# A change to a kernel

A Trainium2 kernel in Tile. Each change is traced through the code before it is run; then its result is given, and at the end why.

## The inputs

From the reference program:

~~~python
D_MODEL = 1024
BATCH = 1
SEQ = 1024
DEPTH = 2
GRID_W = 64
CTX_LEN = 256
HEAD_DIM = 64
ATTN_HEADS = 8
ATTN_KV_HEADS = 2
ATTN_GROUP = ATTN_HEADS // ATTN_KV_HEADS
ATTN_WIDTH = ATTN_HEADS * HEAD_DIM
KV_WIDTH = ATTN_KV_HEADS * HEAD_DIM
ATTN_SCALE = HEAD_DIM ** -0.5
Q_BLOCK = 128
ROPE_THETA = 10000.0
HYENA_WIDTH = 256
HYENA_ORDER = 2
SHORT_CONV = 3
FILTER_BANDS = 16
FILTER_EMB = 1 + 2 * FILTER_BANDS
FILTER_HIDDEN = 64
HYENA_TARGET = 1e-2
HYENA_FAST_DECAY_PCT = 0.3
HYENA_SLOW_DECAY_PCT = 1.5
HYENA_MIN_DECAY = math.log(HYENA_TARGET) / HYENA_SLOW_DECAY_PCT
HYENA_MAX_DECAY = math.log(HYENA_TARGET) / HYENA_FAST_DECAY_PCT
GLA_HEADS = 4
GLA_DK = 32
GLA_DV = 64
GLA_K_WIDTH = GLA_HEADS * GLA_DK
GLA_V_WIDTH = GLA_HEADS * GLA_DV
GLA_GATE_RANK = 16
GLA_GATE_TAU = 16.0
GLA_CHUNK = 64
MIX_WIDTH = ATTN_WIDTH + HYENA_WIDTH + GLA_V_WIDTH
FFN_HIDDEN = -(-8 * D_MODEL // (3 * 256)) * 256
N_MOD = 6
NORM_EPS = 1e-6
IN_WIDTH = sum(IN_SPLITS)
~~~

The reference program's inputs, by name, type and shape:

~~~text
x: float32 [1, 1024, 1024]
c: float32 [1, 1024]
ctx: float32 [1, 256, 1024]
c_ctx: float32 [1024]
ada_w: float32 [2, 1024, 6144]
ada_b: float32 [2, 6144]
norm1_g: float32 [2, 1024]
w_in: float32 [2, 1024, 2336]
q_norm_g: float32 [2, 64]
k_norm_g: float32 [2, 64]
hy_conv_w: float32 [2, 3, 768]
hy_conv_b: float32 [2, 768]
filt_w1: float32 [2, 33, 64]
filt_b1: float32 [2, 64]
filt_w2: float32 [2, 64, 64]
filt_b2: float32 [2, 64]
filt_w3: float32 [2, 64, 1024]
filt_freq: float32 [2, 64]
hy_bias: float32 [2, 2, 256]
gla_gate_w: float32 [2, 2, 16, 128]
gla_gate_b: float32 [2, 2, 128]
out_norm_g: float32 [2, 1024]
w_out: float32 [2, 1024, 1024]
norm2_g: float32 [2, 1024]
ffn_w1: float32 [2, 1024, 2816]
ffn_w3: float32 [2, 1024, 2816]
ffn_w2: float32 [2, 2816, 1024]
final_norm_g: float32 [1024]
~~~

## The kernel

This version passes the check below. Parts that the changes do not touch are left out, as marked.

~~~python
import math
from contextlib import ExitStack
import numpy as np
import concourse.bass as bass
import concourse.tile as tile
from concourse import mybir
F32 = mybir.dt.float32
F32R = mybir.dt.float32r
BF16 = mybir.dt.bfloat16
U32 = mybir.dt.uint32
AF = mybir.ActivationFunctionType
ALU = mybir.AluOpType
AX = mybir.AxisListType
P = 128
D = 1024
KC = D // P
NLAT, NCTX = 1024, 256
NTOK = NLAT + NCTX
BLK = [(0, 512), (512, 512), (1024, 256)]
DEPTH = 2
HID = 2816
NHC = HID // P
EPS = 1e-6
TWO_PI = 2.0 * math.pi
MAGIC = 1.5 * 2.0 ** 23
C_Q, C_K, C_V, C_HY, C_GQ, C_GK, C_GV, C_GR, C_GF = 0, 512, 640, 768, 1536, 1664, 1792, 2048, 2304
R_ADAB, R_N1, R_N2, R_CW, R_CB, R_HB, R_GB, R_ON, R_END = 0, 48, 56, 64, 82, 88, 92, 94, 102
def _round12(a):
    b = np.asarray(a, np.float32).view(np.uint32).astype(np.uint64)
    b = (b + 0x7FF + ((b >> 12) & 1)) & ~np.uint64(0xFFF)
    return b.astype(np.uint32).view(np.float32)
def _hilo(m):
    m = np.asarray(m, np.float64)
    hi = _round12(m.astype(np.float32))
    lo = _round12((m - hi).astype(np.float32))
    return hi, lo
def _pk(m):
    t, k = m.shape
    return np.stack([x.reshape(t // P, P, k).transpose(1, 0, 2).reshape(P, -1) for x in _hilo(m)])
# ... lines 40 to 55 left out
    def half(L):
        k, s = np.arange(L // 2), np.arange(L // 2)
        return np.cos(np.pi * (2 * k[None] + 1) * (2 * s[:, None] + 1) / (2 * L))
# ... lines 59 to 88 left out
OFF = {}
# ... lines 90 to 93 left out
DFT_W = _o
HYB = {1024: 6, 512: 4, 256: 8, "my": 6, "spec": 3, "t": 2}
class Builder:
    def __init__(self, tc, A, out, dbg=None):
        self.tc, self.nc, self.A, self.out = tc, tc.nc, A, out
        self.dbg = dbg or {}
        self.uid = 0
        self.epoch, self.sines = None, []
    def nm(self, s):
        self.uid += 1
        return f"{s}_{self.uid}"
    def dump(self, name, ap):
        if name in self.dbg:
            self.nc.sync.dma_start(out=self.dbg[name], in_=ap)
    def pool(self, name, bufs=1, **kw):
        return self.tc.tile_pool(name=self.nm(name), bufs=bufs, **kw)
    def t(self, pool, shape, dt, tag, bufs=None):
        kw = {} if bufs is None else {"bufs": bufs}
        return pool.tile(shape, dt, name=self.nm(tag), tag=tag, **kw)
    def ps(self, role=None):
        role = self.role if role is None else role
        if role is None:
            role = self.cyc[self.nps % len(self.cyc)]
            self.nps += 1
        banks = self.banks[role]
        self.turn[role] = (self.turn[role] + 1) % len(banks)
        return self.psum.tile([P, 512], F32, name=self.nm("ps"), tag=f"ps{banks[self.turn[role]]}", bufs=1)
    def roles(self, *banks):
        self.banks, self.turn = banks, [-1] * len(banks)
    def act_table(self, name):
        if self.epoch is not None:
            self.epoch.__exit__(None, None, None)
        ins = self.nc.scalar.preload_act_table_set(name)
        self.tc.keep_in_program_order(ins)
        for i in self.sines:
            self.tc.add_manual_dep(ins.ins, i.ins.name,
                                   mybir.DependencyInfo(mybir.DependencyClass.NoSync, mybir.DependencyReason.DATA), reason="sine")
        self.sines = []
        self.epoch = self.tc.issue_after(getattr(ins, "ins", ins))
        self.epoch.__enter__()
    def mm(self, out, w, x, start, stop):
        self.nc.tensor.matmul(out, w, x, start=start, stop=stop)
    def mm3(self, out, w, x, start, stop):
        self.mm(out, w[0], x[0], start, False)
        self.mm(out, w[0], x[1], False, False)
        self.mm(out, w[1], x[0], False, stop)
    def tr(self, out, in_, n=P):
        self.nc.tensor.transpose(out, in_, self.ident[:n, :n])
    def lo(self, eng, out, x, hi):
        eng.tensor_tensor(out=out, in0=x, in1=hi.bitcast(F32), op=ALU.subtract)
    def rsqrt(self, pool, v, n, tag, eps=None, bufs=2):
        nc = self.nc
        r = self.t(pool, [P, 512], F32, tag, bufs)[:, :n]
        w = self.t(pool, [P, 512], F32, tag, bufs)[:, :n]
        if eps is None:
# ... lines 149 to 151 left out
        nc.scalar.activation(r, r, AF.Exp, scale=-0.5)
# ... lines 153 to 156 left out
    def setup(self, es):
        nc, tc, A = self.nc, self.tc, self.A
        self.role, self.nps, self.cyc = None, 0, (0, 1, 2, 3)
        self.roles((0, 1), (2, 3), (4, 5), (6, 7))
        self.psum = es.enter_context(tc.tile_pool(name="psum", bufs=8, space=bass.MemoryType.PSUM))
        self.const = es.enter_context(tc.tile_pool(name="const", bufs=1, side="right"))
        self.dram = es.enter_context(tc.tile_pool(name="dram", bufs=1, space=bass.MemoryType.DRAM))
# ... lines 164 to 181 left out
        self.mod = [self.t(cp, [P, 48, 2], F32, f"mod{l}") for l in range(DEPTH)]
# ... lines 183 to 185 left out
        self.gk_d = self.t(d, [2, P, NTOK], F32, "gk_d")
        self.gv_d = self.t(d, [P, 10, 256], F32, "gv_d")
        self.gqk_d = self.t(d, [2, P, NTOK], F32, "gqk_d")
        self.gr_d = self.t(d, [2, P, NTOK], F32, "gr_d")
        self.v_d = self.t(d, [P, 10, P], F32, "v_d")
        self.qT_d = self.t(d, [4, P, NTOK], F32, "qT_d")
        self.kT_d = self.t(d, [P, NTOK], F32, "kT_d")
        self.y_d = self.t(d, [8, P, NTOK], F32, "y_d")
        self.h_d = self.t(d, [8, P, NTOK], F32, "h_d")
        self.sp_d = [self.t(d, [2, 2, P, 18, P], F32, f"sp_d{l}") for l in range(DEPTH)]
        self.spc_d = self.t(d, [2, 2, P, 6, P], F32, "spc_d")
        self.f2_d = self.t(d, [2, 64, NTOK], F32, "f2_d")
    def vectors(self, vp, silb, ahead):
        nc, A = self.nc, self.A
        for srcs in ((("c", None, 8), ("c_ctx", None, 8)),
                     (("filt_b1", None, 1), ("filt_b2", None, 1), ("filt_freq", None, 1),
                      ("hy_conv_w", R_CW, 18), ("hy_conv_b", R_CB, 6), ("hy_bias", R_HB, 4), ("gla_gate_b", R_GB, 2),
                      ("out_norm_g", R_ON, 8), ("final_norm_g", None, 8)),
                     (("ada_b", R_ADAB, 48), ("norm1_g", R_N1, 8), ("norm2_g", R_N2, 8))):
# ... lines 205 to 229 left out
    def ada_bias(self, l, part, c0, n):
        r = R_ADAB + part * 8 + c0 // P
        m = part * 8 + c0 // P
        return self.mod[l][:, m:m + n, :], self.vec[l][:, r:r + n].unsqueeze(2).to_broadcast([P, n, 2])
    def ada_raw(self, l, part, k, wp):
        raw = self.t(wp, [P, D], F32, "ada", 6)
        self.ada_last = self.nc.sync.dma_start(out=raw, in_=self.A["ada_w"][l, k * P:(k + 1) * P, part * D:(part + 1) * D])
        return raw
    def ada_pe(self, l, part, wp, silb, ahead=()):
        nc = self.nc
        ps = [self.ps(), self.ps()]
# ... lines 241 to 246 left out
        for i in range(2):
# ... lines 248 to 256 left out
            nc.vector.tensor_tensor(out=out, in0=sums, in1=bias, op=ALU.add)
    def ada_dve(self, l, part, half, wp):
        nc = self.nc
        acc = [self.t(wp, [P, 512], F32, "acc", 2) for w in range(2)]
# ... lines 261 to 270 left out
        def finish():
            ps = self.ps()
            for w in range(2):
                self.mm(ps[64 * w:64 * w + 64], self.ones[:, :64], acc[w], True, True)
            rows = self.t(wp, [P, 512], F32, "nacc", 1)[:65]
            nc.scalar.copy(rows, ps[:65])
            ps = self.ps()[:, :4 * 65].rearrange("p (m r) -> p m r", m=4)
            for m in range(4):
                self.tr(ps[:, m], rows[:, m * P:(m + 1) * P], 65)
            out, bias = self.ada_bias(l, part, c0, 4)
            nc.vector.tensor_tensor(out=out, in0=ps[:, :, 0:65:64], in1=bias, op=ALU.add)
        return finish
    def norm_scale(self, l, which):
        nc = self.nc
        sc = self.mod[l][:, (1 if which == 1 else 4) * 8:(1 if which == 1 else 4) * 8 + 8, :]
        g = self.vec[l][:, (R_N1 if which == 1 else R_N2):(R_N1 if which == 1 else R_N2) + 8]
        a = self.t(self.const, [P, 8, 2], F32, f"nsc{l}{which}")
        nc.vector.tensor_scalar(out=a, in0=sc, scalar1=-0.5, scalar2=-0.5, op0=ALU.mult, op1=ALU.add)
        nc.vector.tensor_tensor(out=a, in0=a, in1=g.unsqueeze(2).to_broadcast([P, 8, 2]), op=ALU.mult)
        return a
    def square(self, h, k, n, tp, acc):
        nc = self.nc
        if k == 0:
            acc = self.t(tp, [P, 512], F32, "nacc", 1)[:, :n]
            nc.scalar.activation(acc, h[:, k, :], AF.Square)
            return acc
        sq = self.t(tp, [P, 512], F32, "nsq", 2)[:, :n]
        nc.scalar.activation(sq, h[:, k, :], AF.Square)
        nc.vector.tensor_tensor(out=acc, in0=acc, in1=sq, op=ALU.add)
        if k < KC - 1:
            return acc
        m = n // P
        ps = self.ps(1)[:, :m]
        for j in range(m):
            self.mm(ps[:, j:j + 1], acc[:, j * P:(j + 1) * P], self.onesd[:, 0:1], True, True)
        return self.inv_rms(ps, m, tp)
    def inv_rms(self, ps, m, tp):
        nc = self.nc
        r = self.t(tp, [P, 4], F32, "nrs", 3)[:, :m]
        nc.vector.tensor_scalar(out=r, in0=ps, scalar1=EPS, scalar2=None, op0=ALU.add)
        nc.gpsimd.tensor_tensor(out=r, in0=r, in1=self.mh[:, :m], op=ALU.pow)
        return r
    def spread(self, r, n, tp):
        dg = self.t(tp, [P, 4, P], F32, "nsq", 2)[:, :n // P]
        for j in range(n // P):
            self.nc.vector.tensor_scalar(out=dg[:, j], in0=self.ident, scalar1=r[:, j:j + 1], scalar2=-2.0, op0=ALU.mult, op1=ALU.mult)
        ps = self.ps(1)[:, :n]
        self.mm(ps, self.ones, dg.rearrange("p j t -> p (j t)"), True, True)
        return ps
    def norm_u(self, h, u, scale, shift, r, tp, pool=(), tags=("s", "acc")):
        nc = self.nc
        n = h.shape[2]
        for k in range(KC):
# ... lines 324 to 329 left out
            else:
                nc.scalar.activation(hi, x, AF.Identity, bias=shift[:, k:k + 1])
                nc.vector.scalar_tensor_tensor(out=lo, in0=x, scalar=shift[:, k:k + 1], in1=hi.bitcast(F32),
                                               op0=ALU.add, op1=ALU.subtract)
    def load_w(self, src, n=P, wp=None, raws=None, lo_eng=None):
        nc = self.nc
        raw = self.t(raws or self.wp, [P, KC, P], F32, "raw", 1)
        nc.sync.dma_start(out=raw[:, :, :n], in_=src.rearrange("(k p) c -> p k c", p=P))
        if wp:
            hl = self.t(wp, [P, 2, KC, P], F32R, "hl", 1)
        else:
            self.nhl = 1 - self.nhl
            hl = self.hl[:, self.nhl * 2048:self.nhl * 2048 + 2048].rearrange("p (s k c) -> p s k c", s=2, k=KC)
        self.split(raw[:, :, :n], hl[:, 0, :, :n], hl[:, 1, :, :n], lo_eng)
        return hl
    def split(self, raw, hi, lo, lo_eng=None):
        self.nc.scalar.copy(hi, raw)
        self.lo(lo_eng or self.nc.gpsimd, lo, raw, hi)
    def load_h(self, hp, xp):
        nc, A = self.nc, self.A
        self.h = [self.t(hp, [P, KC, n], F32, f"h{b}") for b, (o, n) in enumerate(BLK)]
        def load(tci):
            src = A["x"][0, tci * P:(tci + 1) * P] if tci < 8 else A["ctx"][0, (tci - 8) * P:(tci - 7) * P]
            x = self.t(xp, [P, D], F32, "x", 4)
            nc.sync.dma_start(out=x, in_=src)
            return x
# ... lines 356 to 380 left out
    def sin_arg(self, pool, ps, b, fr, n):
# ... lines 382 to 392 left out
        return o
    def filter_mlp(self, fp, up):
        nc, A = self.nc, self.A
        w1 = self.t(fp, [33, P], F32, "fw1")
        w2 = self.t(fp, [P, P], F32, "fw2")
# ... lines 398 to 406 left out
        for o, m in BLK:
# ... lines 408 to 413 left out
            nc.sync.dma_start(out=self.f2_d.rearrange("l p t -> (l p) t")[:, o:o + m], in_=h2)
    def load_dft(self, hp):
        dft = self.t(hp, [P, 2, DFT_W], F32R, "dft", 1)
        for c0, c1 in ((0, OFF["n512"]), (OFF["n512"], DFT_W)):
            for s in range(2):
                self.nc.gpsimd.dma_start(out=dft[:, s, c0:c1], in_=self.A["c_dft"][s][:, c0:c1])
        return dft
    def filter_body(self, l, kinds, fp):
        nc, A = self.nc, self.A
        def pg():
            return self.t(fp, [P, 1024], F32, "pg", 4)
        X = self.t(fp, [P, NTOK], F32R, "X", 1)
# ... lines 426 to 519 left out
        spectra(*prev)
    def start(self, hp, sp, up, tp, u):
        nc = self.nc
        self.roles((0, 1), (2, 3, 4), (5,), (6, 7))
# ... lines 524 to 526 left out
        raws = []
        def ahead():
            yield next(x)
            for k in range(6):
                yield raws.append(self.ada_raw(0, 1, k, sp))
# ... lines 532 to 538 left out
        for _ in mlp:
# ... lines 540 to 556 left out
    def phase1(self, l):
        nc, A = self.nc, self.A
        last = l == DEPTH - 1
        W = A["w_in"][l]
        with ExitStack() as es:
# ... lines 562 to 565 left out
            if l == 0:
                up = es.enter_context(self.pool("u", reuse_waits="tile"))
                hp = self.hpool.__enter__()
                with self.pool("n1", reuse_waits="tile") as tp, self.pool("start") as sp:
                    self.start(hp, sp, up, tp, u)
            else:
# ... lines 572 to 578 left out
            if l:
                self.auxp.__exit__(None, None, None)
            fc = self.pool("filt", reuse_waits="tile")
            fp = fc.__enter__()
            self.roles((0, 1), (2, 3, 4), (5, 6, 7))
            self.nmy = 2
            self.filter_body(l, "l" if last else "lc", fp)
            self.cyc = (2,)
            tpc = self.pool("t1", 2, side="right", reuse_waits="tile")
            tp = tpc.__enter__()
            def fm(c0, blocks, evict, n=P, hl=None):
                hl = hl or self.load_w(W[:, c0:c0 + n], n)
                for b in blocks:
                    ps = self.ps()[:n, :BLK[b][1]]
                    for k in range(KC):
                        self.mm3(ps, (hl[:, 0, k, :n], hl[:, 1, k, :n]), (u[b][:, 0, k, :], u[b][:, 1, k, :]), k == 0, k == KC - 1)
                    evict(b, ps)
# ... lines 596 to 603 left out
                def ev(b, ps, x=x):
                    nc.scalar.copy(x[:, pos[b]:pos[b] + BLK[b][1]], ps)
# ... lines 606 to 621 left out
                def evr(b, ps, g=g, e=e):
                    o, n = BLK[b]
                    gb = g[:, o:o + n]
                    self.log_sigmoid(e[:, o:o + n], gb, ps)
                    nc.scalar.activation(gb, gb, AF.Exp)
                    nc.vector.tensor_tensor(out=gb, in0=ps, in1=gb, op=ALU.mult)
                fm(C_GR + m * P, latb, evr)
                nc.sync.dma_start(out=self.gr_d[m][:, :nl], in_=g[:, :nl])
            for i, (c, blocks, n, scale) in enumerate(((C_GQ, latb, nl, 32.0 ** -0.5), (C_GK, allb, NTOK, 1.0))):
                x = self.t(tp, [P, NTOK + 4], F32, "cx")
                def evqk(b, ps, x=x, scale=scale):
                    o, n = BLK[b]
                    nc.scalar.activation(x[:, o:o + n], ps, AF.Copy, scale=scale)
                hl = self.load_w(W[:, c:c + P], P)
                if i:
                    fc.__exit__(None, None, None)
                    self.w1 = es.enter_context(self.pool("w1", 1, reuse_waits="tile"))
                    gv = self.load_tm([W[:, C_GV:C_GV + 256], W[:, C_GF:C_GF + 32]], self.w1)
                fm(c, blocks, evqk, hl=hl)
# ... lines 641 to 643 left out
            tpc.__exit__(None, None, None)
            with self.pool("t1q", 2, reuse_waits="tile") as tp:
                with self.pool("t1g", 2, reuse_waits="tile") as tg:
                    self.gla_prep(l, last, gv, tg, u)
                self.atp = self.pool("attn", side="right", reuse_waits="tile")
                self.qkv(l, last, W, tp, u)
                ap = self.atp.__enter__()
# ... lines 651 to 659 left out
    def open_w(self):
        self.wpc = self.pool("wts", 1, reuse_waits="tile")
        self.wp = self.wpc.__enter__()
        self.hl = self.t(self.wp, [P, 2 * 2048], F32R, "hl", 1)
        self.nhl = 0
    def close_w(self):
        self.wpc.__exit__(None, None, None)
    def open_u0(self):
        self.u0p = self.pool("u0", 1, reuse_waits="tile")
        self.up0 = self.u0p.__enter__()
    def norm1(self, l, b, r, up):
        w = 0 if b < 2 else 1
        u = self.norm1_u[b] = self.t(up if b else self.up0, [P, 2, KC, BLK[b][1]], F32R, f"u{b}")
        self.norm_u(self.h[b], u, self.n1a[:, :, w], self.mod[l][:, 0:8, w], r, self.aux, (1, 3, 5, 7))
    def load_tm(self, srcs, wp=None):
        nc = self.nc
        hl, o, i = None, 0, 0
# ... lines 677 to 688 left out
    def tm(self, u, hl, n, tci):
        b, o = min(tci // 4, 2), (tci % 4) * P
        ps = self.ps()[:, :n]
        for k in range(KC):
            x = (u[b][:, 0, k, o:o + P], u[b][:, 1, k, o:o + P])
            self.mm(ps, x[0], hl[:, 0, k, :n], k == 0, False)
            self.mm(ps, x[0], hl[:, 1, k, :n], False, False)
            self.mm(ps, x[1], hl[:, 0, k, :n], False, k == KC - 1)
        return ps
    def log_sigmoid(self, e, out, ps, m=None, b=None):
        nc = self.nc
        nc.scalar.activation(e, ps, AF.Abs, bias=0.0 if b is None else b)
        nc.scalar.activation(e, e, AF.Exp, scale=-1.0)
        nc.scalar.activation(e, e, AF.Ln, bias=1.0)
        if b is None:
            nc.vector.scalar_tensor_tensor(out=out, in0=ps, scalar=0.0, in1=e, op0=ALU.min, op1=ALU.subtract)
        else:
            nc.vector.tensor_scalar(out=m, in0=ps, scalar1=b, scalar2=0.0, op0=ALU.add, op1=ALU.min)
            nc.vector.tensor_tensor(out=out, in0=m, in1=e, op=ALU.subtract)
    def gla_prep(self, l, last, gv, tp, u):
        nc, A = self.nc, self.A
        v = self.vec[l]
        hl, n = gv
# ... lines 712 to 739 left out
        for d in range(2):
# ... lines 741 to 746 left out
            G = self.t(tp, [P, NTOK], F32, "t5", 3)
# ... lines 748 to 763 left out
            E = self.t(tp, [P, NTOK], F32, "t5", 3)
# ... lines 765 to 770 left out
    def qkv(self, l, last, W, tp, u):
        nc, A = self.nc, self.A
# ... lines 773 to 807 left out
        def feature_major(xs, dst, c0):
            n = len(xs) * P
            ps = self.ps()[:, :n]
            for j, x in enumerate(xs):
                self.tr(ps[:, j * P:(j + 1) * P], x)
            f = self.t(tp, [P, 512], F32, "hf")[:, :n]
            nc.scalar.copy(f, ps)
            nc.scalar.dma_start(out=dst[:, c0 * P:c0 * P + n], in_=f)
        hl, n = self.load_tm([W[:, C_K:C_K + 256]])
        V = self.t(tp, [P, 10, P], F32, "V", 1)
# ... lines 818 to 838 left out
    def headnorm(self, tp, o, chunk, b0, n, l, v=None, gate=None, q=None):
# ... lines 840 to 867 left out
    def attn_q(self, ap, h, ops, b):
# ... lines 869 to 871 left out
        nt = n // P
        raw = self.t(self.ap0, [P, 512], F32, "qd", 3)[:, :n]
# ... lines 874 to 877 left out
        Z = self.zt[self.nz % 4]
# ... lines 879 to 882 left out
        kb = BLK if b < 2 else BLK[2:]
# ... lines 884 to 889 left out
        ps = self.ps(0)[:, :n]
# ... lines 891 to 894 left out
    def attn_o(self, ap, ops, b, Q):
# ... lines 896 to 898 left out
        X = self.ps(2)[:, :n]
        k0 = 0 if b < 2 else 8
        acc = [None, None]
# ... lines 902 to 922 left out
    def attention(self, l, last, ap, np_):
# ... lines 924 to 927 left out
        def queries(i):
            if i >= len(jobs):
                return None
            kvh, pr, b = jobs[i]
            if kvh not in ops:
                ops[kvh] = self.attn_kv(ap, kvh)
            return [self.attn_q(ap, kvh * 4 + pr * 2 + j, ops[kvh], b) for j in range(2)]
        Q = queries(0)
        yield
        for i, (kvh, pr, b) in enumerate(jobs):
# ... lines 938 to 940 left out
            Q = nxt
# ... lines 942 to 952 left out
            self.headnorm(np_, ot, kvh * 2 + pr, BLK[b][0], n, l, v=e)
    def hyena(self, l, last, hp, np_, dp):
        nc = self.nc
        self.nmy = self.hyb["my"]
        def load(n, t0, hf):
            z = self.t(hp, [P, n], F32, f"sg{n}", self.hyb[n])
            nc.sync.dma_start(out=z, in_=self.hy_d[hf][:, t0:t0 + n])
            return z
# ... lines 961 to 963 left out
        def job(kind, n, t0, hf):
            z = zs.pop(0) if zs else load(n, t0, hf)
            for order in range(2):
                yield from self.hyena_conv(l, kind, n, t0, order, hf, z, dft, hp)
            for o in range(0, n, 512):
                m = min(512, n - o)
                self.headnorm(np_, z[:, o:o + m], 4 + hf, t0 + o, m, l)
        for kind, n, t0 in [("l", NLAT, 0)] + ([] if last else [("c", NCTX, NLAT)]):
            jobs = [job(kind, n, t0, hf) for hf in range(2)]
            while jobs:
                jobs = [j for j in jobs if next(j, self) is not self]
    def halves(self, s, L, tile):
        nc = self.nc
        d, c = tile(L), tile(L)
        nc.gpsimd.tensor_tensor(out=c, in0=s[:, 0:L], in1=s[:, L:2 * L], op=ALU.add)
        nc.vector.tensor_tensor(out=d, in0=s[:, 0:L], in1=s[:, L:2 * L], op=ALU.subtract)
        return d, c
    def fold(self, f, d, L, cyc):
        nc = self.nc
        h = L // 2
        a, b = d[:, 0:h], d[:, h:L]
        if cyc:
            nc.vector.tensor_tensor(out=f[:, 0:h], in0=a, in1=b[:, ::-1], op=ALU.add)
            nc.vector.tensor_tensor(out=f[:, h:L], in0=a, in1=b[:, ::-1], op=ALU.subtract)
        else:
            nc.vector.tensor_tensor(out=f[:, 0:h], in0=a, in1=b[:, ::-1], op=ALU.subtract)
            nc.vector.tensor_tensor(out=f[:, h:L], in0=a[:, ::-1], in1=b, op=ALU.add)
    def mat(self, dft, nm, i, c0, w, cols):
        o = OFF[nm] + i * w + c0
        return dft[:, 0, o:o + cols], dft[:, 1, o:o + cols]
    def groups(self, levels):
        return [[x] for x in levels[:-2]] + [levels[-2:]]
    def transform(self, group, dft, hp):
        nc = self.nc
        chunks = [(L, j, f) for L, f in group for j in range(max(L, 256) // 256)]
# ... lines 999 to 1010 left out
        for c in range(0, len(chunks), 2):
# ... lines 1012 to 1022 left out
            yield [(L, k) for L, k, f in chunks[c:c + 2]], ps
    def hyena_conv(self, l, kind, n, t0, order, hf, z, dft, hp):
        nc = self.nc
        spec = (self.sp_d[l] if kind == "l" else self.spc_d)[order, hf]
        def sig(L):
            return self.t(hp, [P, L], F32, f"sg{L}", self.hyb[L])
# ... lines 1029 to 1117 left out
    def gla(self, l, last, gp, np_):
        nc, A = self.nc, self.A
# ... lines 1120 to 1130 left out
        for d in range(2):
            order = [8, 9] + list(range(8)) if d == 0 else [9, 8] + list(range(7, -1, -1))
            S = None
            for i, c in enumerate(order):
# ... lines 1135 to 1151 left out
                S = S2
# ... lines 1153 to 1195 left out
    def phase2(self, l):
        last = l == DEPTH - 1
        with ExitStack() as es:
            ap = es.enter_context(self.pool("attn1", side="right", reuse_waits="tile"))
            npa = es.enter_context(self.pool("hna", 2, side="right", reuse_waits="tile"))
            self.role = 3
            self.hyb = HYB
            self.roles((0, 1, 2), (3, 4), (5,), (6, 7))
            with (self.pool("hn", 1, side="right", reuse_waits="tile") as np_, self.pool("dft", 1, reuse_waits="tile") as dp,
                  self.pool("hy", 1, reuse_waits="tile") as hp):
                self.hyena(l, last, hp, np_, dp)
            self.open_w()
            np_ = es.enter_context(self.pool("hng", 2, side="right", reuse_waits="tile"))
            with self.pool("gla", 1, reuse_waits="tile") as gp:
                for _ in self.gla(l, last, gp, np_):
                    pass
# ... lines 1212 to 1217 left out
        self.cyc = (0,)
    def phase34(self, l):
        nc, A = self.nc, self.A
        last = l == DEPTH - 1
        blks = [0, 1] if last else [0, 1, 2]
        self.open_u0()
        self.auxp = self.pool("aux", 1, side="right", reuse_waits="tile")
        aux = self.aux = self.auxp.__enter__()
        self.hpool = self.pool("h", 1, side="right", reuse_waits="tile")
        hp = self.hpool.__enter__()
        self.h = [self.t(hp, [P, KC, n], F32, f"h{b}") for b, (o, n) in enumerate(BLK)]
        u, r, fin, a = {}, {}, None, None
        ada = [(l, part, i) for part in (4, 3) for i in range(2)] if l == 0 else []
        def norm2(b, up):
            w, n = 0 if b < 2 else 1, BLK[b][1]
            u[b] = self.t(up, [P, 2, KC, n], F32R, f"u{b}")
            self.norm_u(self.h[b], u[b], a[:, :, w], self.mod[l][:, 24:32, w], self.spread(r[b], n, aux), aux, (1, 3, 5, 7))
        def ada_next():
            nonlocal fin
            if fin:
                fin()
            fin = self.ada_dve(*ada.pop(0), aux) if ada else None
        ys = {}
        def mixed(b, yp, yr):
            o, n = BLK[b]
            for k in range(KC):
                raw = self.t(yr, [P, 512], F32, "yr", 4)[:, :n]
                ld = nc.sync.dma_start(out=raw, in_=self.y_d[k][:, o:o + n])
                y = self.t(yp, [P, 2, n], F32R, f"y{b}", 8)
                self.split(raw, y[:, 0], y[:, 1], nc.vector)
                ys[b, k] = y
            with self.tc.issue_after(ld.ins):
                for k in range(KC):
                    nc.sync.dma_start(out=self.h[b][:, k, :], in_=self.h_d[k][:, o:o + n])
        with self.pool("y", reuse_waits="tile") as yr:
            mixed(0, yr, yr)
            for m in self.w_out(l, [0], ys, yr):
                if m in (1, 5):
                    ada_next()
            yc = self.pool("y1", reuse_waits="tile")
            yp = yc.__enter__()
            for b in blks[1:]:
# ... lines 1260 to 1262 left out
                    self.act_table("silu_and_others")
                if m < 3:
                    ada_next()
                if m == (0 if last else 3):
                    a = self.norm_scale(l, 2)
                    for k in range(KC):
                        r[0] = self.square(self.h[0], k, BLK[0][1], aux, r.get(0))
                    norm2(0, self.up0)
            yc.__exit__(None, None, None)
        with ExitStack() as es:
            self.upc = self.pool("u", reuse_waits="tile")
            up = self.upc.__enter__()
            if last:
                es.push(self.upc)
            wp = es.enter_context(self.pool("w4", 1, reuse_waits="tile"))
            weights = {}
            def load(m):
                c = slice(m * P, (m + 1) * P)
                ws = []
                for i, src in enumerate((A["ffn_w1"], A["ffn_w3"])):
                    j = 2 * m + i
                    ws.append(self.load_w(src[l][:, c], wp=wp if j % 3 == 2 else None, raws=wp if i else None))
                weights[m] = ws
            load(0)
            for b in blks[1:]:
                for k in range(KC):
                    r[b] = self.square(self.h[b], k, BLK[b][1], aux, r.get(b))
                norm2(b, up)
            gp = es.enter_context(self.pool("g", 2, reuse_waits="tile"))
            fp = es.enter_context(self.pool("fin", 2, reuse_waits="tile")) if last else None
            if last:
                self.fdg = self.t(fp, [P, KC, P], F32, "fdg", 1)
                for k in range(KC):
                    nc.gpsimd.tensor_scalar(out=self.fdg[:, k], in0=self.ident, scalar1=self.fng[:, k:k + 1], scalar2=0.0, op0=ALU.mult, op1=ALU.add)
            nt = NLAT if last else NTOK
            if not last:
                ada = [(l, 5, i) for i in range(2) if l == 0] + [(l + 1, p, i) for p in range(6) for i in range(2)]
            ws, w2s, gs = {}, {}, {}
            self.norm1_u, norm1 = {}, None
            def hidden(m, b):
                o, n = BLK[b]
                p1, p3 = self.ps()[:, :n], self.ps()[:, :n]
                for ps, wt in zip((p1, p3), ws[m]):
                    for k in range(KC):
                        self.mm3(ps, (wt[:, 0, k], wt[:, 1, k]), (u[b][:, 0, k], u[b][:, 1, k]), k == 0, k == KC - 1)
                s = self.t(aux, [P, 512], F32, "s", 2)[:, :n]
                nc.scalar.activation(s, p1, AF.Silu)
                nc.vector.tensor_tensor(out=s, in0=p3, in1=s, op=ALU.mult)
                nc.scalar.copy(gs[m][:, 0, o:o + n], s)
                self.lo(nc.vector, gs[m][:, 1, o:o + n], s, gs[m][:, 0, o:o + n])
            for m0 in range(0, NHC, 2):
                end = m0 == NHC - 2
                for m in range(m0, m0 + 2):
                    if m not in weights:
                        load(m)
                    ws[m] = weights.pop(m)
                    gs[m] = self.t(gp, [P, 2, nt], F32R, "g")
                    raw = self.t(wp, [P, KC, P], F32, "raw", 1)
                    nc.sync.dma_start(out=raw.rearrange("p a b -> p (a b)"), in_=A["ffn_w2"][l][m * P:(m + 1) * P, :])
                    w2s[m] = self.t(wp, [P, 2, KC, P], F32R, "w2", 2)
                    self.split(raw, w2s[m][:, 0], w2s[m][:, 1])
                    for b in blks if m < NHC - 1 else ():
                        hidden(m, b)
                    for _ in range(m + 1 if m < 2 else 0):
                        ada_next()
                if end and not last:
                    self.n1a = self.norm_scale(l + 1, 1)
                rngs = [(b, 0, BLK[b][1]) for b in blks]
                if end and last:
                    rngs = [(0, 0, 512), (1, 0, 256), (1, 256, 256)]
                    hidden(NHC - 1, 0)
                    hidden(NHC - 1, 1)
                for b, s, n in rngs:
                    o = BLK[b][0] + s
                    w, r = 0 if b < 2 else 1, None
                    if end and not last:
                        hidden(NHC - 1, b)
                        if norm1:
                            self.norm1(l + 1, *norm1, up)
                    for k in range(KC):
                        ps = self.ps()[:, :n]
                        for m in (m0, m0 + 1):
                            self.mm3(ps, (w2s[m][:, 0, k], w2s[m][:, 1, k]), (gs[m][:, 0, o:o + n], gs[m][:, 1, o:o + n]),
                                     m == m0, m > m0)
                        h = self.h[b][:, k, s:s + n]
                        nc.vector.scalar_tensor_tensor(out=h, in0=ps, scalar=self.mod[l][:, 40 + k, w:w + 1], in1=h,
                                                       op0=ALU.mult, op1=ALU.add)
                        if end:
                            r = self.square(self.h[b][:, :, s:s + n], k, n, aux, r)
                    if end and last:
                        self.finish(b, s, n, r, fp)
                    elif end:
                        norm1 = b, self.spread(r, n, aux)
                for _ in range(2 if m0 < 8 else 1):
                    ada_next()
            if norm1:
                self.norm1(l + 1, *norm1, up)
        if last:
            self.hpool.__exit__(None, None, None)
            self.auxp.__exit__(None, None, None)
            self.u0p.__exit__(None, None, None)
            self.close_w()
    def w_out(self, l, blks, ys, yp):
        nc = self.nc
        for m in range(8):
            hl = self.load_w(self.A["w_out"][l][:, m * P:(m + 1) * P], raws=yp if m % 2 else None)
            for b in blks:
                n, w = BLK[b][1], 0 if b < 2 else 1
                ps = self.ps()[:, :n]
                for k in range(KC):
                    self.mm3(ps, (hl[:, 0, k], hl[:, 1, k]), (ys[b, k][:, 0], ys[b, k][:, 1]), k == 0, k == KC - 1)
                h = self.h[b][:, m, :]
                nc.vector.scalar_tensor_tensor(out=h, in0=ps, scalar=self.mod[l][:, 16 + m, w:w + 1], in1=h,
                                               op0=ALU.mult, op1=ALU.add)
            yield m
    def finish(self, b, s, n, r, tp):
        nc = self.nc
        o = BLK[b][0] + s
        for j in range(n // P):
            ot = self.t(tp, [P, D], F32, "ot")
            for g in range(2):
                ps = self.ps()
                for k in range(4):
                    self.mm(ps[:, k * P:(k + 1) * P], self.h[b][:, 4 * g + k, s + j * P:s + (j + 1) * P], self.fdg[:, 4 * g + k], True, True)
                if g:
                    nc.vector.tensor_scalar(out=ot[:, g * 512:(g + 1) * 512], in0=ps, scalar1=r[:, j:j + 1], scalar2=None, op0=ALU.mult)
                else:
                    nc.scalar.activation(ot[:, g * 512:(g + 1) * 512], ps, AF.Copy, scale=r[:, j:j + 1])
            nc.sync.dma_start(out=self.out[0, o + j * P:o + (j + 1) * P], in_=ot)
    def build(self):
        with ExitStack() as es:
            self.act_table("silu_and_others")
            self.setup(es)
            self.hpool = self.pool("h", 1, side="right")
            for l in range(DEPTH):
                self.phase1(l)
                self.phase2(l)
                self.phase34(l)
            self.epoch.__exit__(None, None, None)
_INS = ["x", "c", "ctx", "c_ctx", "ada_w", "ada_b", "norm1_g", "w_in", "q_norm_g", "k_norm_g", "hy_conv_w", "hy_conv_b",
        "filt_w1", "filt_b1", "filt_w2", "filt_b2", "filt_w3", "filt_freq", "hy_bias", "gla_gate_w", "gla_gate_b",
        "out_norm_g", "w_out", "norm2_g", "ffn_w1", "ffn_w3", "ffn_w2", "final_norm_g"]
def kernel(**inputs):
# ... lines 1406 to 1408 left out
    arrays, A = {}, {}
    data = {n: np.ascontiguousarray(inputs[n]) for n in _INS}
    data.update({n: np.ascontiguousarray(a) for n, a in _consts().items()})
    for n, a in data.items():
        arrays[f"in_{n}"] = a
        A[n] = nc.dram_tensor(f"in_{n}", a.shape, mybir.dt.from_np(a.dtype), kind="ExternalInput").ap()
    out = nc.dram_tensor("out_0", (1, NLAT, D), F32, kind="ExternalOutput").ap()
# ... lines 1416 to 1420 left out
~~~

## The check

Each version is built for the chip and then run in the instruction-level simulator with its race detector on. The run must end, and the outputs must be finite and agree with the reference within bounds. A version can fail by a data race, a semaphore race, a deadlock, NaN or inf, wrong values, a read of memory that it has not written, or a refusal by the build. The simulator fills memory that was never written with NaN and refuses most reads of bytes that still belong to an earlier tile. Tile gives a tile its slot at its first write; tiles of one tag take their slots in the order in which the code first writes them, while other ready work may be reordered; a deadlock over slots is found when the kernel is built.

## Change 1, to the kernel above

~~~diff
--- before.py
+++ after.py
@@ -131,12 +131,12 @@
         self.sines = []
         self.epoch = self.tc.issue_after(getattr(ins, "ins", ins))
         self.epoch.__enter__()
-    def mm(self, out, w, x, start, stop):
-        self.nc.tensor.matmul(out, w, x, start=start, stop=stop)
-    def mm3(self, out, w, x, start, stop):
-        self.mm(out, w[0], x[0], start, False)
-        self.mm(out, w[0], x[1], False, False)
-        self.mm(out, w[1], x[0], False, stop)
+    def mm(self, out, w, x, start, stop, **kw):
+        self.nc.tensor.matmul(out, w, x, start=start, stop=stop, **kw)
+    def mm3(self, out, w, x, start, stop, **kw):
+        self.mm(out, w[0], x[0], start, False, **kw)
+        self.mm(out, w[0], x[1], False, False, **kw)
+        self.mm(out, w[1], x[0], False, stop, **kw)
     def tr(self, out, in_, n=P):
         self.nc.tensor.transpose(out, in_, self.ident[:n, :n])
     def lo(self, eng, out, x, hi):
@@ -192,6 +192,7 @@
         self.kT_d = self.t(d, [P, NTOK], F32, "kT_d")
         self.y_d = self.t(d, [8, P, NTOK], F32, "y_d")
         self.h_d = self.t(d, [8, P, NTOK], F32, "h_d")
+        self.g_d = self.t(d, [NHC, P, NTOK], F32, "g_d")
         self.sp_d = [self.t(d, [2, 2, P, 18, P], F32, f"sp_d{l}") for l in range(DEPTH)]
         self.spc_d = self.t(d, [2, 2, P, 6, P], F32, "spc_d")
         self.f2_d = self.t(d, [2, 64, NTOK], F32, "f2_d")
@@ -1269,77 +1270,69 @@
                         r[0] = self.square(self.h[0], k, BLK[0][1], aux, r.get(0))
                     norm2(0, self.up0)
             yc.__exit__(None, None, None)
+        nt = NLAT if last else NTOK
+        usc = self.pool("us", 1, reuse_waits="tile")
+        us = usc.__enter__()
+        B = {n: self.t(us, [P, 2, 4, 512], F32R, n) for n in ("T3", "T4", "B22", "T1", "T2")}
+        B["B11"], B["B21"] = u[0][:, :, 0:4], u[0][:, :, 4:8]
+        if not last:
+            ada = [(l, 5, i) for i in range(2)] + [(l + 1, p, i) for p in range(6) for i in range(2)]
+        for b in blks[1:]:
+            for k in range(KC):
+                r[b] = self.square(self.h[b], k, BLK[b][1], aux, r.get(b))
+            if b == 2:
+                norm2(2, us)
+            else:
+                self.norm_sums(B, a[:, :, 0], self.mod[l][:, 24:32, 0], self.spread(r[0], 512, aux), self.spread(r[1], 512, aux), aux)
+        self.hpool.__exit__(None, None, None)
+        with self.pool("up", 1, side="right", reuse_waits="tile") as wp:
+            self.up(l, B, u.get(2), wp, ada_next, 0 if last else 14)
+        usc.__exit__(None, None, None)
+        self.roles((6, 7, 0, 1, 2, 3), (4, 5))
+        self.cyc = (0,)
         with ExitStack() as es:
-            self.upc = self.pool("u", reuse_waits="tile")
-            up = self.upc.__enter__()
-            if last:
-                es.push(self.upc)
-            wp = es.enter_context(self.pool("w4", 1, reuse_waits="tile"))
-            weights = {}
-            def load(m):
-                c = slice(m * P, (m + 1) * P)
-                ws = []
-                for i, src in enumerate((A["ffn_w1"], A["ffn_w3"])):
-                    j = 2 * m + i
-                    ws.append(self.load_w(src[l][:, c], wp=wp if j % 3 == 2 else None, raws=wp if i else None))
-                weights[m] = ws
-            load(0)
-            for b in blks[1:]:
+            if not last:
+                self.upc = self.pool("u", reuse_waits="tile")
+                up = self.upc.__enter__()
+            self.hpool = self.pool("h", 1, reuse_waits="tile")
+            hp = self.hpool.__enter__()
+            self.h = [self.t(hp, [P, KC, n], F32, f"h{b}") for b, (o, n) in enumerate(BLK)]
+            for b in blks:
+                o, n = BLK[b]
                 for k in range(KC):
-                    r[b] = self.square(self.h[b], k, BLK[b][1], aux, r.get(b))
-                norm2(b, up)
-            gp = es.enter_context(self.pool("g", 2, reuse_waits="tile"))
-            fp = es.enter_context(self.pool("fin", 2, reuse_waits="tile")) if last else None
+                    nc.sync.dma_start(out=self.h[b][:, k, :], in_=self.h_d[k][:, o:o + n])
+            wp = es.enter_context(self.pool("w4", 1, side="right", reuse_waits="tile"))
+            gp = es.enter_context(self.pool("g", 2, side="right", reuse_waits="tile"))
+            fp = es.enter_context(self.pool("fin", 2, side="right", reuse_waits="tile")) if last else None
             if last:
                 self.fdg = self.t(fp, [P, KC, P], F32, "fdg", 1)
                 for k in range(KC):
                     nc.gpsimd.tensor_scalar(out=self.fdg[:, k], in0=self.ident, scalar1=self.fng[:, k:k + 1], scalar2=0.0, op0=ALU.mult, op1=ALU.add)
-            nt = NLAT if last else NTOK
-            if not last:
-                ada = [(l, 5, i) for i in range(2) if l == 0] + [(l + 1, p, i) for p in range(6) for i in range(2)]
-            ws, w2s, gs = {}, {}, {}
             self.norm1_u, norm1 = {}, None
-            def hidden(m, b):
-                o, n = BLK[b]
-                p1, p3 = self.ps()[:, :n], self.ps()[:, :n]
-                for ps, wt in zip((p1, p3), ws[m]):
-                    for k in range(KC):
-                        self.mm3(ps, (wt[:, 0, k], wt[:, 1, k]), (u[b][:, 0, k], u[b][:, 1, k]), k == 0, k == KC - 1)
-                s = self.t(aux, [P, 512], F32, "s", 2)[:, :n]
-                nc.scalar.activation(s, p1, AF.Silu)
-                nc.vector.tensor_tensor(out=s, in0=p3, in1=s, op=ALU.mult)
-                nc.scalar.copy(gs[m][:, 0, o:o + n], s)
-                self.lo(nc.vector, gs[m][:, 1, o:o + n], s, gs[m][:, 0, o:o + n])
             for m0 in range(0, NHC, 2):
                 end = m0 == NHC - 2
-                for m in range(m0, m0 + 2):
-                    if m not in weights:
-                        load(m)
-                    ws[m] = weights.pop(m)
-                    gs[m] = self.t(gp, [P, 2, nt], F32R, "g")
-                    raw = self.t(wp, [P, KC, P], F32, "raw", 1)
+                w2s, gs = {}, {}
+                for m in (m0, m0 + 1):
+                    raw = self.t(wp, [P, KC, P], F32, "raw", 2)
                     nc.sync.dma_start(out=raw.rearrange("p a b -> p (a b)"), in_=A["ffn_w2"][l][m * P:(m + 1) * P, :])
-                    w2s[m] = self.t(wp, [P, 2, KC, P], F32R, "w2", 2)
+                    w2s[m] = self.t(wp, [P, 2, KC, P], F32R, "w2", 3)
                     self.split(raw, w2s[m][:, 0], w2s[m][:, 1])
-                    for b in blks if m < NHC - 1 else ():
-                        hidden(m, b)
-                    for _ in range(m + 1 if m < 2 else 0):
-                        ada_next()
+                    raw = self.t(gp, [P, nt], F32, "graw", 2)
+                    nc.sync.dma_start(out=raw, in_=self.g_d[m][:, :nt])
+                    gs[m] = self.t(gp, [P, 2, nt], F32R, "g", 3)
+                    self.split(raw, gs[m][:, 0], gs[m][:, 1])
                 if end and not last:
                     self.n1a = self.norm_scale(l + 1, 1)
                 rngs = [(b, 0, BLK[b][1]) for b in blks]
                 if end and last:
                     rngs = [(0, 0, 512), (1, 0, 256), (1, 256, 256)]
-                    hidden(NHC - 1, 0)
-                    hidden(NHC - 1, 1)
                 for b, s, n in rngs:
                     o = BLK[b][0] + s
                     w, r = 0 if b < 2 else 1, None
-                    if end and not last:
-                        hidden(NHC - 1, b)
-                        if norm1:
+                    for k in range(KC):
+                        if k == 2 and norm1:
                             self.norm1(l + 1, *norm1, up)
-                    for k in range(KC):
+                            norm1 = None
                         ps = self.ps()[:, :n]
                         for m in (m0, m0 + 1):
                             self.mm3(ps, (w2s[m][:, 0, k], w2s[m][:, 1, k]), (gs[m][:, 0, o:o + n], gs[m][:, 1, o:o + n]),
@@ -1353,7 +1346,7 @@
                         self.finish(b, s, n, r, fp)
                     elif end:
                         norm1 = b, self.spread(r, n, aux)
-                for _ in range(2 if m0 < 8 else 1):
+                if m0 < 8:
                     ada_next()
             if norm1:
                 self.norm1(l + 1, *norm1, up)
@@ -1362,6 +1355,131 @@
             self.auxp.__exit__(None, None, None)
             self.u0p.__exit__(None, None, None)
             self.close_w()
+    def norm_sums(self, B, scale, shift, r0, r1, tp):
+        nc = self.nc
+        def block(b, k, r):
+            x = self.t(tp, [P, 512], F32, ("s", "acc")[b], 2)
+            nc.vector.scalar_tensor_tensor(out=x, in0=self.h[b][:, k, :], scalar=scale[:, k:k + 1], in1=r, op0=ALU.mult, op1=ALU.mult)
+            nc.scalar.activation(x, x, AF.Identity, bias=shift[:, k:k + 1])
+            return x
+        def out(name, k, x, eng):
+            self.split(x, B[name][:, 0, k], B[name][:, 1, k], eng)
+        for k in range(4):
+            b12, b11 = block(1, k, r1), block(0, k, r0)
+            nc.gpsimd.tensor_tensor(out=b11, in0=b12, in1=b11, op=ALU.subtract)
+            out("T1", k, b11, nc.vector)
+            b22 = block(1, k + 4, r1)
+            nc.gpsimd.tensor_tensor(out=b12, in0=b22, in1=b12, op=ALU.subtract)
+            out("T3", k, b12, nc.gpsimd)
+            out("B22", k, b22, nc.vector)
+            b21 = block(0, k + 4, r0)
+            nc.gpsimd.tensor_tensor(out=b11, in0=b22, in1=b11, op=ALU.subtract)
+            out("T2", k, b11, nc.vector)
+            nc.gpsimd.tensor_tensor(out=b21, in0=b21, in1=b11, op=ALU.subtract)
+            out("T4", k, b21, nc.gpsimd)
+    def up(self, l, B, uc, wp, ada_next, nada):
+        nc, A = self.nc, self.A
+        self.roles((6,), (7,), (0,), (1,), (2,), (3,), (4, 5))
+        self.cyc = (6,)
+        extra = 3 if uc is not None else 6
+        nring = 0
+        def ring():
+            nonlocal nring
+            i = nring % (4 + extra)
+            nring += 1
+            if i < 4:
+                return self.hl[:, i * 1024:(i + 1) * 1024].rearrange("p (s k c) -> p s k c", s=2, k=4)
+            return self.t(wp, [P, 2, 4, P], F32R, "hs", extra)
+        def parts(a):
+            x = ring()
+            self.split(a, x[:, 0], x[:, 1])
+            return x
+        def tile(n=512):
+            return self.t(wp, [P, 512], F32, "c", 9)[:, :n]
+        def product(ps, a, b, start, more=False):
+            for k in range(4):
+                self.mm3(ps, (a[:, 0, k], a[:, 1, k]), (b[:, 0, k], b[:, 1, k]), start and k == 0, k == 3, skip_group_check=True)
+        def store(m, b, g):
+            o, n = BLK[b]
+            nc.sync.dma_start(out=self.g_d[m][:, o:o + n], in_=g)
+        def gated(m, b, x, y):
+            nc.scalar.activation(x, x, AF.Silu)
+            nc.vector.tensor_tensor(out=x, in0=x, in1=y, op=ALU.mult)
+            store(m, b, x)
+        for p in range(0, NHC, 2):
+            W = []
+            for src in (A["ffn_w1"], A["ffn_w3"]):
+                raws = []
+                for i in range(2):
+                    raw = self.t((self.wp, wp)[i], [P, KC, P], F32, "raw", 1 if i == 0 else 2)
+                    nc.sync.dma_start(out=raw, in_=src[l][:, (p + i) * P:(p + i + 1) * P].rearrange("(k p) c -> p k c", p=P))
+                    raws.append(raw)
+                W.append({"A11": raws[0][:, 0:4], "A12": raws[0][:, 4:8], "A21": raws[1][:, 0:4], "A22": raws[1][:, 4:8]})
+            def summed(w, out, x, y, op):
+                z = tile().rearrange("p (k c) -> p k c", k=4)
+                nc.vector.tensor_tensor(out=z, in0=W[w][x], in1=W[w][y], op=op)
+                W[w][out] = z
+            a, d, s1, s2, s5 = ([None, None] for _ in range(5))
+            hl = [{}, {}]
+            for w in range(2):
+                bk = self.ps(3 * w + 1)
+                hl[w]["A12"] = parts(W[w]["A12"])
+                product(bk, hl[w]["A12"], B["B21"], True)
+                hl[w]["A11"] = parts(W[w]["A11"])
+                a[w] = self.ps(3 * w)
+                product(a[w], hl[w]["A11"], B["B11"], True)
+                s1[w] = tile()
+                nc.scalar.copy(s1[w], a[w])
+                nc.vector.tensor_tensor(out=s1[w], in0=bk, in1=s1[w], op=ALU.add)
+            gated(p, 0, s1[0], s1[1])
+            def context(m, x, y):
+                if uc is None:
+                    return
+                ps = []
+                for w in range(2):
+                    ps.append(self.ps()[:, :NCTX])
+                    for k in range(KC):
+                        v = hl[w][x if k < 4 else y]
+                        self.mm3(ps[w], (v[:, 0, k % 4], v[:, 1, k % 4]), (uc[:, 0, k], uc[:, 1, k]), k == 0, k == KC - 1)
+                g = tile(NCTX)
+                nc.scalar.activation(g, ps[0], AF.Silu)
+                nc.vector.tensor_tensor(out=g, in0=ps[1], in1=g, op=ALU.mult)
+                store(m, 2, g)
+            context(p, "A11", "A12")
+            for w in range(2):
+                summed(w, "S1", "A21", "A22", ALU.add)
+                d[w] = self.ps(3 * w + 2)
+                product(d[w], parts(W[w]["S1"]), B["T1"], True)
+                s5[w] = tile()
+                nc.scalar.copy(s5[w], d[w])
+            for w in range(2):
+                summed(w, "S2", "S1", "A11", ALU.subtract)
+                product(a[w], parts(W[w]["S2"]), B["T2"], False)
+                s2[w] = tile()
+                nc.scalar.copy(s2[w], a[w])
+            for w in range(2):
+                summed(w, "S4", "A12", "S2", ALU.subtract)
+                product(d[w], parts(W[w]["S4"]), B["B22"], False)
+                nc.vector.tensor_tensor(out=s2[w], in0=d[w], in1=s2[w], op=ALU.add)
+            gated(p, 1, s2[0], s2[1])
+            for w in range(2):
+                summed(w, "S3", "A11", "A21", ALU.subtract)
+                product(a[w], parts(W[w]["S3"]), B["T3"], False)
+                nc.vector.tensor_tensor(out=s5[w], in0=a[w], in1=s5[w], op=ALU.add)
+            gated(p + 1, 1, s5[0], s5[1])
+            for w in range(2):
+                hl[w]["A22"] = parts(W[w]["A22"])
+                product(a[w], hl[w]["A22"], B["T4"], False)
+            g = tile()
+            nc.scalar.activation(g, a[0], AF.Silu)
+            nc.vector.tensor_tensor(out=g, in0=a[1], in1=g, op=ALU.mult)
+            store(p + 1, 0, g)
+            if uc is not None:
+                for w in range(2):
+                    hl[w]["A21"] = parts(W[w]["A21"])
+                context(p + 1, "A21", "A22")
+            for _ in range(2 if p < 6 else 1 if nada else 0):
+                ada_next()
     def w_out(self, l, blks, ys, yp):
         nc = self.nc
         for m in range(8):
@@ -1374,6 +1492,7 @@
                 h = self.h[b][:, m, :]
                 nc.vector.scalar_tensor_tensor(out=h, in0=ps, scalar=self.mod[l][:, 16 + m, w:w + 1], in1=h,
                                                op0=ALU.mult, op1=ALU.add)
+                nc.sync.dma_start(out=self.h_d[m][:, BLK[b][0]:BLK[b][0] + n], in_=h)
             yield m
     def finish(self, b, s, n, r, tp):
         nc = self.nc
~~~

### Trace

1. The hunks in order.
 - `mm`/`mm3` forward `**kw` to matmul.
 - `g_d` [22, P, 1280] F32 is added in DRAM.
 - `phase34` gets a pool `us` (T3, T4, B22, T1, T2, and u2 when l = 0), closes `h`, calls `self.up` with pool `up`, then reopens `h` from `h_d`. The down product runs from pools `w4` (`raw` 2, `w2` 3) and `g` (`graw` 2, `g` 3), and the `ada_next` counts change.
 - `norm_sums` and `up` are new: Winograd products over weight pairs, banks 0 to 7, tags `raw`, `hs`, `c`.
 - `w_out` stores h to `h_d`.

2. Is the algebra right? T1 = B12−B11, T3 = B22−B12, T2 = B22−T1, T4 = B21−T2. S1 = A21+A22, S2 = S1−A11, S4 = A12−S2, S3 = A11−A21. Bank `a` goes P1, then +S2·T2, then +S3·T3, then +A22·T4. C11 = P1+A12·B21. C12 = `d` (S1T1+S4B22) + `s2`. C22 = `a`+`s5`. C21 = U3−A22(T2−B21). All four are the Winograd results, so the values agree.

3. Does `norm_sums` overwrite early? For k = 0, `b11` becomes T1 and is split before it becomes T2. `b12` becomes T3 only after T1 has read it, and `b21` uses T2 from `b11`. Tags `s` and `acc` carry two tiles each per trip with two slots. A pending `ada_dve` would hold `acc`. For l = 0 the four items get calls at m = 1, 5 and then 0, 1, 2, so the fifth call finishes the last one and `fin` is None. Closed.

4. PSUM in `up`: `ps(0)` is bank 6, `ps(1)` 7, `ps(2)` 0, `ps(3)` 1, `ps(4)` 2, `ps(5)` 3, and context with ada uses 4 and 5. P1 starts with `start=True`; S2, S3 and A22 come with `start=False`. The Trainium skill's PSUM page says a matmul without `first_mm` adds where the bit is set, and that a synchronised read in mid-group is allowed. No other tile shares bank 6 while `a[0]` lives. The accumulation holds.

5. Operands: GpSimd in `norm_sums` and the Vector sums touch SBUF only. Each Vector add on a bank takes one PSUM input, for example `in0=bk, in1=s1[w]`. Legal on that rule.

6. `h_d` is written by `w_out` after each update: blocks 0, then 1 and 2, each m. The reopened `h` reads the same rows, ordered by Tile's DRAM tracking. `g_d[m]` for p and p+1 gets blocks 0 and 1, and 2 when `uc` exists. Every byte that `graw` reads has a writer.

7. Ada count at l = 0: 14 items. `up` makes 2+2+2 plus 8 calls = 14, and m0 = 0 makes the fifteenth, which finishes the last. Parts (l,5) are finished in `up` before `mod[l][:, 40+k]` is read.

8. Are the `raw` slots enough? Per pair, for each `src`, i = 0 takes `self.wp` tag `raw` with bufs 1, and i = 1 takes `wp` tag `raw` with bufs 2. At p = 0 the w1 tile raws[0] fills the one slot of `self.wp`. The w3 tile raws[0] wants that slot and must await the release of w1's, after all its accessors. Those include `summed(0, "S2", "S1", "A11", ...)`, `S4` with A12 and `S3` with A11.

9. Can those accessors run before w3's raw arrives? Each writes a fresh `c` tile. The `c` tiles are first written in code order: s1[0], s1[1], context g, S1(0), s5(0) and so on to S2(0). s1[1] is written by `nc.scalar.copy(s1[w], a[w])` for w = 1, which needs A11(1), cut from w3's raws[0]. So w3's load waits on S2(0), S2(0) waits its turn behind s1[1], and s1[1] waits on w3's load. This is a slot cycle at the first pair on any schedule.

10. Space while `up` is open, l = 0, in KiB. raw 2×4 = 8, `hs` 3×4 = 12, `c` 9×2 = 18: 38, in place of the closed `h` at 40. `us` holds 5×16+16 = 96. Before that close: us 96, u0 32, h 40, wts 20 (hl 16, raw 4) = 188 plus aux and const. The old code's peak: u 48, u0 32, h 40, wts 20, w4 28 (hl 8, raw 4, w2 16), g 20 = 188 plus aux and const. Equal, so this phase fits.

11. Space in the down product, l = 0. `u` 32+16 = 48, written by `norm1` while gs are live; u0 32; h 16+16+8 = 40; wts 20. `w4`: raw 2×4 + w2 3×8 = 32. `g`: graw 2×5 + g 3×10 = 40. Sum 212 KiB = 217,088 bytes. aux adds at least s 4, acc 4, nacc 2, nsq 4 = 14, so 226 KiB = 231,424 bytes before const. The Trainium skill's SBUF page gives 224 KiB active per partition and about 208 usable. All these pools are open together: `u` and `wts` outlive the phase, `u0` and `aux` span it, and `w4`, `g` and `h` serve the loop. The total exceeds even the whole partition.

12. Could pools share? `u` gets u1 at block 2, k = 2 of the last m0, while that trip's `gs` and `w2s` are still being read, and `h` is being updated. No overlap in time frees it, so the overflow stands.

13. Weighing: two faults are certain on every schedule, the `raw` slot cycle in `up` and the overflow of the down product's pools. Scheduling happens on leaving the context, after all pools have been traced with their sizes. A layout that cannot be placed is likely refused before the slot cycle is searched, though a layout done during scheduling would meet the cycle first. The forecast is a build refusal for space, with deadlock the close second.

Verdict before the run: the build refuses it (chance of passing: 2 in 100).

### Result

The version was refused by the build.

~~~text
ValueError: Not enough space for pool "g_2919" with 40 kb per partition, max_allocated=0 in MemoryType.SB. There was 17.5625 kb per partition left
  Pool allocated at kernel.py:1305
  line 1536, in kernel: Builder(tc, A, out).build()
  line 1512, in build: with ExitStack() as es:
~~~

## Trying a fix

Step 11 found it: `g` wants 40 KiB at l = 0 and 17.5625 remain, 22.4375 short. Two-slot `w2` and `g`, one-slot `graw` free 23. Step 9's hidden `raw` cycle needs four live slots; `up` pays with fewer `c` slots and separate `s5`.

~~~diff
--- before.py
+++ after.py
@@ -1316,9 +1316,9 @@
                     raw = self.t(wp, [P, KC, P], F32, "raw", 2)
                     nc.sync.dma_start(out=raw.rearrange("p a b -> p (a b)"), in_=A["ffn_w2"][l][m * P:(m + 1) * P, :])
-                    w2s[m] = self.t(wp, [P, 2, KC, P], F32R, "w2", 3)
+                    w2s[m] = self.t(wp, [P, 2, KC, P], F32R, "w2", 2)
                     self.split(raw, w2s[m][:, 0], w2s[m][:, 1])
-                    raw = self.t(gp, [P, nt], F32, "graw", 2)
+                    raw = self.t(gp, [P, nt], F32, "graw", 1)
                     nc.sync.dma_start(out=raw, in_=self.g_d[m][:, :nt])
-                    gs[m] = self.t(gp, [P, 2, nt], F32R, "g", 3)
+                    gs[m] = self.t(gp, [P, 2, nt], F32R, "g", 2)
                     self.split(raw, gs[m][:, 0], gs[m][:, 1])
                 if end and not last:
@@ -1396,5 +1396,5 @@
             return x
         def tile(n=512):
-            return self.t(wp, [P, 512], F32, "c", 9)[:, :n]
+            return self.t(wp, [P, 512], F32, "c", 6)[:, :n]
         def product(ps, a, b, start, more=False):
             for k in range(4):
@@ -1412,5 +1412,5 @@
                 raws = []
                 for i in range(2):
-                    raw = self.t((self.wp, wp)[i], [P, KC, P], F32, "raw", 1 if i == 0 else 2)
+                    raw = self.t(wp if W or i else self.wp, [P, KC, P], F32, "raw", 3 if W or i else 1)
                     nc.sync.dma_start(out=raw, in_=src[l][:, (p + i) * P:(p + i + 1) * P].rearrange("(k p) c -> p k c", p=P))
                     raws.append(raw)
@@ -1451,5 +1451,5 @@
                 d[w] = self.ps(3 * w + 2)
                 product(d[w], parts(W[w]["S1"]), B["T1"], True)
-                s5[w] = tile()
+                s5[w] = self.t(wp, [P, 512], F32, "s5", 2)
                 nc.scalar.copy(s5[w], d[w])
             for w in range(2):
~~~

Before `g`, 25.5625 KiB remain and it takes 25. In `up` at l = 0, `raw` 12, `hs` 12, `c` 12 and `s5` 4 make 40; with `us`, `u0` and `wts` that is 188 against the 189.5625 which the message implies beside aux and const. Six `c` slots suffice: each sixth-back tile has its last reader earlier in the code. The margins are thin, and left-out lines or a later fault hidden by the refusal could still fail it. Chance of passing: 72 in 100.

The patched version passed the check.

The pass confirms that the tiles fit and that the build finds no slot cycle; the patched version was not run on a chip. It cures the space fault: the product and its tiles stay, and `w2`, `g` and `graw` give up buffers and so some overlap of loads and splits with matmuls. The `raw`, `c` and `s5` edits were not tested alone, so this pass neither shows nor refutes the cycle of step 9.

## Why change 1 failed

The rule is the message's: a pool must fit into what is left of the partition beside every pool still open. Before the change `h` stood in the same sum, but the down product kept two `w2` tiles and two `g` tiles, and its `g` had no `graw`. The change added a third buffer to each of the two tags and two buffers of `graw`: 28 KiB at `l = 0`, where 22.4375 were lacking.

On a chip. The build refuses this version, so no program exists and nothing reaches a chip.

The trace in hindsight. Step 11 decided it: 212 KiB for the pools that it lists and 226 with 14 of `aux` recount correctly, and its figure for `g` is the message's. Step 13 weighed the order of the two refusals rightly as far as the run shows: space was reported first, and no slot cycle was. Step 9's cycle over `raw` follows from the printed lines and the order of first writes within a tag. No run shows it: the failing version was refused before a cycle was reported, and the patched version mended both places at once.

To carry over. When a change opens pools, or adds tags or buffers to them, add up every pool open at the same moment, for each layer, and trace each tag for a tile whose release waits on a later tile that needs its slot.
